# A change to a kernel

A Trainium2 kernel in raw Bass. Each change is traced through the code before it is run; then its result is given, and at the end why.

## The inputs

From the reference program:

~~~python
D_MODEL = 2048
BATCH = 1
SEQ = 256
DEPTH = 2
N_A_LAYERS = DEPTH // 2
N_B_LAYERS = DEPTH - N_A_LAYERS
Q_BLOCK = 128
ROPE_THETA = 10000.0
NORM_EPS = 1e-6
MLA_HEADS = 12
MLA_NOPE_DIM = 128
MLA_ROPE_DIM = 64
MLA_V_DIM = 128
Q_LORA_RANK = 512
KV_LORA_RANK = 512
DIFF_HEADS = 6
DIFF_HEAD_DIM = 128
DIFF_V_DIM = 2 * DIFF_HEAD_DIM
MEM_TOKENS = 256
MEM_HEADS = 4
MEM_HEAD_DIM = 128
D_FF = 5632
CONV_WIDTH = 3
A_IN_WIDTH = Q_LORA_RANK + KV_LORA_RANK + MLA_ROPE_DIM + MEM_HEADS * MEM_HEAD_DIM
B_IN_WIDTH = DIFF_HEADS * 2 * DIFF_HEAD_DIM + MEM_HEADS * MEM_HEAD_DIM
A_OUT_WIDTH = MLA_HEADS * MLA_V_DIM + MEM_HEADS * MEM_HEAD_DIM
B_OUT_WIDTH = DIFF_HEADS * DIFF_V_DIM + MEM_HEADS * MEM_HEAD_DIM
SHARED_KV_WIDTH = DIFF_HEADS * (2 * DIFF_HEAD_DIM + DIFF_V_DIM)
kernel_name = 'hybrid_mla_diffattn_yoco_convffn'
~~~

The reference program's inputs, by name, type and shape:

~~~text
x: float32 [1, 256, 2048]
mem: float32 [1, 256, 2048]
positions: int32 [1, 256]
a_attn_norm_pre: float32 [1, 2048]
a_w_in: float32 [1, 2048, 1600]
a_q_norm: float32 [1, 512]
a_w_uq: float32 [1, 512, 2304]
a_kv_norm: float32 [1, 512]
a_w_ukv: float32 [1, 512, 3072]
a_mem_norm: float32 [1, 2048]
a_w_mem_kv: float32 [1, 2048, 1024]
a_w_o: float32 [1, 2048, 2048]
a_attn_norm_post: float32 [1, 2048]
shared_kv_norm: float32 [2048]
shared_w_kv: float32 [2048, 3072]
b_attn_norm_pre: float32 [1, 2048]
b_w_in: float32 [1, 2048, 2048]
b_lambda_q1: float32 [1, 128]
b_lambda_k1: float32 [1, 128]
b_lambda_q2: float32 [1, 128]
b_lambda_k2: float32 [1, 128]
b_subln: float32 [1, 256]
b_mem_norm: float32 [1, 2048]
b_w_mem_kv: float32 [1, 2048, 1024]
b_w_o: float32 [1, 2048, 2048]
b_attn_norm_post: float32 [1, 2048]
ffn_norm_pre: float32 [2, 2048]
ffn_w_in: float32 [2, 2048, 11264]
ffn_conv_w: float32 [2, 3, 11264]
ffn_conv_b: float32 [2, 11264]
ffn_w_out: float32 [2, 5632, 2048]
ffn_norm_post: float32 [2, 2048]
~~~

## The kernel

This version passes the check below. Parts that the changes do not touch are left out, as marked.

~~~python
import math
from contextlib import ExitStack
import numpy as np
import concourse.bass as bass
from concourse import mybir
P = 128
F32 = mybir.dt.float32
F32R = mybir.dt.float32r
BF16 = mybir.dt.bfloat16
I32 = mybir.dt.int32
ALU = mybir.AluOpType
ACT = mybir.ActivationFunctionType
# ... lines 13 to 15 left out
TT = S // P
D = 2048
KC = D // P
# ... lines 19 to 23 left out
FC = F // P
EPS = 1e-6
LAMBDA_INIT = 0.8 - 0.6 * math.exp(-0.3)
THETA = 10000.0
SCALE_A = float(NOPE + RD) ** -0.5
# ... lines 29 to 35 stand in the diff
LEAD = R
DSTEPS = KC // 2
LSTEPS = LORA // P // 2
FSTEPS = FC // 2
FJ = F // 512
# ... lines 41 to 48 left out
OA, OA_T = UKV + 6 * LSTEPS, UKV_T + 6
IN0, IN0_T = OA + 4 * DSTEPS, OA_T + 4
OUT0, OUT0_T = IN0 + 2 * FJ * DSTEPS, IN0_T + 2 * FJ
SKV, SKV_T = OUT0 + 4 * FSTEPS, OUT0_T + 4
BQ, BQ_T = SKV + BH * DSTEPS, SKV_T + BH
OB, OB_T = BQ + 4 * DSTEPS, BQ_T + 4
IN1, IN1_T = OB + 4 * DSTEPS, OB_T + 4
OUT1, OUT1_T = IN1 + 2 * FJ * DSTEPS, IN1_T + 2 * FJ
STEPS = OUT1 + 4 * FSTEPS
# ... lines 58 to 69 stand in the diff
                  ("ffn_pre", 2 * KC), ("q_norm", 4), ("kv_norm", 4), ("subln", 2)):
    GAIN_ROWS[_name] = _row
    _row += _n
# ... lines 73 to 87 left out
def val(const, per, i):
    return const if i is None else i * per + const
def program(nc, x_in, mem_in, positions, inv_freq, w, vec, out):
    with ExitStack() as ctx:
        sem = lambda name: ctx.enter_context(nc.semaphore(name))
# ... lines 93 to 95 left out
        KB = 1024
        X0, XT0, RING0, KVB0, H0, M0 = 0, 16 * KB, 48 * KB, 96 * KB, 104 * KB, 192 * KB
        x = at("x", [P, TT, D], F32, X0)
# ... lines 99 to 103 left out
        y_f = at("y_f", [P, TT, D], F32, XT0)
        gain_f = at("gain_f", [P, D], F32, XT0 + 16 * KB)
# ... lines 106 to 109 left out
        mem = at("mem", [P, 2, D], F32, H0 + 64 * KB)
# ... lines 111 to 140 left out
        y_o = at("y_o", [P, TT, D], F32, H0 + 24 * KB)
        gain_o = at("gain_o", [P, D], F32, H0 + 80 * KB)
# ... lines 143 to 160 left out
        nrm = at("nrm", [P, 8], F32, m + 4288)
# ... lines 162 to 179 left out
        def gain_row(s, c):
            if s < QLAT:
                return GAIN_ROWS["a_mem" if s < MEMB else "b_mem"] + 2 * ((s - MEMA) % DSTEPS) + c
            return GAIN_ROWS["shared" if s < BQ else "b_pre"] + 2 * ((s - SKV) % DSTEPS) + c
        def gain_in_split(s):
            return s < QLAT or SKV <= s < OB
        ps = ctx.enter_context(nc.psum_tensor("ps", [P, 8, 512], F32))
# ... lines 187 to 193 left out
        out_stored = sem("out_stored")
# ... lines 195 to 197 left out
        step_used = sem("step_used")
# ... lines 199 to 201 left out
        pair_dve = sem("pair_dve")
# ... lines 203 to 210 left out
        sq_ready = sem("sq_ready")
        sq_dve = sem("sq_dve")
        ss_ready = sem("ss_ready")
# ... lines 214 to 219 stand in the diff
        rope_ready = sem("rope_ready")
        range_ready = sem("range_ready")
        trig_ready = sem("trig_ready")
# ... lines 223 to 247 left out
        def _(sp):
            def load(s, src, per=0, i=None, width=1024):
                if s >= R:
                    sp.wait_ge(lo_ready, val(s - R + 1, per, i))
                dst = w_raw[:, s % R, 0:width]
                sp.dma_start(dst.rearrange("p (c n) -> p c n", c=src.shape[1]), src)\
                    .then_inc(w_landed[s % R], 16)
            def tile(s0, name, steps, n0, per=0, i=None, width=512, first=0):
                cols = slice(n0, n0 + width) if i is None else bass.ds(n0, width)
# ... lines 257 to 270 left out
            def mem_piece(k):
                a, z = MEM_PIECES[k]
                sp.dma_start(mem[:, :, a:z], mem_in.rearrange("(t p) n -> p t n", p=P)[:, :, a:z])\
                    .then_inc(mem_landed[k], 16)
            def rope_inputs():
                sp.dma_start(lam_rows[:, :, :].rearrange("p k n -> p (k n)"),
                             vec["lambda"].partition_broadcast(P)).then_inc(rope_landed, 16)
                sp.dma_start(freq[:, :], inv_freq.partition_broadcast(P)).then_inc(rope_landed, 16)
                for t in range(TT):
                    sp.dma_start(pos_i[:, t:t + 1],
                                 positions[t * P:(t + 1) * P].rearrange("(p a) -> p a", a=1))\
                        .then_inc(rope_landed, 16)
            sp.dma_start(gain_rows[0:N_GAIN, :], vec["gains"]).then_inc(gains_landed, 16)
# ... lines 284 to 296 left out
            with sp.Fori(0, 2) as i:
                for j in range(2):
                    tile(OA + j * DSTEPS, "a_w_o", DSTEPS, i * 1024 + 512 * j, 2 * DSTEPS, i)
            for layer, s_in, s_out in ((0, IN0, OUT0), (1, IN1, OUT1)):
                if layer == 1:
                    with sp.Fori(0, BH // 2) as i:
                        for j in range(2):
                            tile(SKV + j * DSTEPS, "shared_w_kv", DSTEPS, i * 1024 + 512 * j,
                                 2 * DSTEPS, i)
                    with sp.Fori(0, 2) as i:
# ... lines 307 to 311 left out
                with sp.Fori(0, FJ) as i:
                    tile(s_in, f"ffn_w_in{layer}", DSTEPS, i * 512, 2 * DSTEPS, i)
                    tile(s_in + DSTEPS, f"ffn_w_in{layer}", DSTEPS, i * 512 + F, 2 * DSTEPS, i)
                with sp.Fori(0, 2) as i:
# ... lines 316 to 328 stand in the diff
            nc.gpsimd.memset(ident[:, :], 0.0).then_inc(pool_step, 1)
            nc.gpsimd.memset(ident_b[:, :], 0.0).then_inc(pool_step, 1)
            nc.gpsimd.memset(mask_b[:, :], 0.0).then_inc(pool_step, 1)
# ... lines 332 to 339 left out
            nc.gpsimd.memset(ones[:, :], 1.0).then_inc(consts_ready, 1)
            pool.wait_ge(tr_copied, 4)
            pool.wait_ge(trig_ready, 1)
# ... lines 343 to 356 stand in the diff
                if tile_no >= 2:
                    pe.wait_ge(pair_act, val(tile_no - 1, per, i))
                    pe.wait_ge(pair_dve, val(tile_no - 1, per, i))
            def product(s0, steps, tile_no, xhi, xlo, parts, width=512, chunks=2, per=0, i=None,
# ... lines 361 to 365 left out
                turns = [(k, [part]) for part in parts for k in early]
                turns += [(k, parts) for k in range(lead, steps - hold)]
                turns += [(k, [part]) for part in parts for k in held]
                for k, parts_now in turns:
                    single = k in early or k in held
                    part_no = parts.index(parts_now[0]) if single else None
                    if part_no in (None, 0):
                        pe.wait_ge(lo_ready, val(s0 + k + 1, per, i))
                    for step, part, semaphore, value in late:
                        if k == step and part == part_no:
                            pe.wait_ge(semaphore, value)
                    slot = (s0 + k) % R
                    for c in range(chunks):
# ... lines 379 to 383 left out
                        for mode, bank, o0, on, tok, cols in parts_now:
                            rows = RD if bank >= 4 else P
                            dst = ps[0:rows, bank if bank >= 4 else pair + bank, o0:o0 + on]
                            first = n_ch == 0 and bank not in seen
                            seen.add(bank)
# ... lines 389 to 393 left out
                            for q, (st, mv) in enumerate(pairs):
                                mm = nc.tensor.matmul(dst, st, mv, start=first and q == 0,
# ... lines 396 to 398 left out
                    if not single or parts_now[0] is parts[-1]:
                        mm.then_inc(step_used, 1)
# ... lines 401 to 406 left out
            def merged_product(s0, tile_no, base, per=0, i=None, per_t=0, late=(), after=None):
                release(tile_no, per_t, i)
                for k in range(DSTEPS):
                    pe.wait_ge(lo_ready, val(s0 + k + 1, per, i))
                    for step, semaphore, value in late:
                        if k == step:
                            pe.wait_ge(semaphore, value)
# ... lines 414 to 416 left out
                    end = k == DSTEPS - 1
# ... lines 418 to 436 left out
                    mm.then_inc(step_used, 1)
# ... lines 438 to 457 left out
            def phase_free():
                if done["N"]:
                    pe.wait_ge(tr_lo, done["N"])
# ... lines 461 to 473 left out
            def norm_transpose(src, chunks, diag_no, diag=diag):
                phase_free()
                pe.wait_ge(diag_ready, diag_no)
                for g in range(chunks // 2):
                    if g >= 4:
                        pe.wait_ge(tr_lo, done["N"] + g - 3)
# ... lines 480 to 510 left out
            def attend(items, km, vm, first_item, tiles_before):
                phase_free()
                pe.wait_ge(pair_act, tiles_before)
                pe.wait_ge(pair_dve, tiles_before)
                t0 = first_item
                def scores(t):
# ... lines 517 to 526 left out
                    else:
                        for j in range(2 if kind == "diff" else 1):
                            b = 2 * (t % 2) + j if is_b else t % 4
                            for q in range(TT):
                                dst = ps[:, b, P * q:P * q + (q + 1) * P]
# ... lines 532 to 548 left out
                def transposes(t):
# ... lines 550 to 554 left out
                    dst = ps[:, 4 + t % 2, :]
# ... lines 556 to 562 left out
                def outputs(t):
# ... lines 564 to 568 left out
                    dst = ps[:, 6 + t % 2, :]
# ... lines 570 to 650 left out
            done["N"] += DSTEPS
# ... lines 652 to 677 left out
            pe.wait_ge(tr_lo, done["N"])
# ... lines 679 to 686 left out
            def ffn_in(s_in, t_in, pieces, diag_no):
                phase_free()
                pe.wait_ge(x_piece, pieces + 1)
                for g in range(4):
# ... lines 691 to 697 stand in the diff
                done["C"] += 1
# ... lines 699 to 705 stand in the diff
                        token_row(diag_no)
                pe.wait_ge(pair_act, t_in)
                pe.wait_ge(pair_dve, t_in)
# ... lines 709 to 718 left out
            ffn_in(IN0, IN0_T, PIECES_IN0, 4)
            def skv_transposes(k, part):
                if part == 1 and k == FSTEPS - 2:
                    phase_free()
                    pe.wait_ge(x_piece, PIECES_SKV + 1)
                    for g in range(4):
                        x_transpose(g, [0]).then_inc(tr_ready, 1)
            for j in range(4):
                product(OUT0 + j * FSTEPS, FSTEPS, OUT0_T + j, hT_hi, hT_lo, n_parts(),
                        late=[(FSTEPS - 2, None, h_lo, h_count[0])] if j == 0 else (),
                        hold=HOLD if j % 2 else 0, turn_done=skv_transposes if j == 3 else None)
            skv_n = done["N"]
            done["N"] += 12
            def skv_groups(k, part):
                if part == 0 and k in (LEAD - 2, LEAD - 1):
                    a = k - LEAD + 2
                    pe.wait_ge(x_piece, PIECES_SKV + 2 + a)
                    for g in (2 * a, 2 * a + 1):
# ... lines 737 to 743 stand in the diff
            skv_tile = lambda j, **kw: product(SKV + j * DSTEPS, DSTEPS, SKV_T + j, xbT_hi, xbT_lo,
                                               n_parts(), **kw)
            c0 = groups_before(T_KB, "C")
# ... lines 747 to 772 left out
            base_n = done["N"]
# ... lines 774 to 783 left out
            done["N"] += BH
# ... lines 785 to 790 left out
        def _(act):
            n_split = [0]
            count = {"tr": 0, "std": 0, "held": 0}
            def split(s, per=0, i=None):
# ... lines 795 to 798 left out
                if s >= R:
                    act.wait_ge(step_used, val(s - R + 1, per, i))
# ... lines 801 to 821 left out
            def root(width, t0=0, t1=TT):
                count["std"] += 1
                act.wait_ge(ss_ready, count["std"])
                nc.scalar.activation(nrm[:, 2 + t0:2 + t1], nrm[:, t0:t1], ACT.Sqrt,
                                     bias=eps[:, :], scale=1.0 / width).then_inc(std_ready, 1)
# ... lines 827 to 875 left out
            def kv_epilogue(t, kT, heads, s_end):
                act.wait_ge(step_used, s_end)
                nc.scalar.activation(kT[:, heads, :].rearrange("p h s -> p (h s)"),
                                     ps[:, 2 * (t % 2), :], ACT.Copy).then_inc(pair_act, 1)
            def mem_v_epilogue(t, v, heads, s_end):
                act.wait_ge(step_used, s_end)
# ... lines 882 to 912 left out
            def latent_epilogue(k, t, s_end):
                act.wait_ge(step_used, s_end)
# ... lines 915 to 918 left out
                act.wait_ge(pair_dve, t + 1)
                squares([(lat[:, k, u, :], ssp[:, u, 0:1]) for u in range(TT)])
                root(LORA)
            def to_turn(dst, src):
                return nc.scalar.activation(dst, src, ACT.Copy).then_inc(raw_ready, 1)
            def raw_epilogue(t, width, s_end):
                act.wait_ge(step_used, s_end)
# ... lines 926 to 938 left out
            act.wait_ge(step_used, UQ)
# ... lines 940 to 946 left out
            for j in range(6):
# ... lines 948 to 950 left out
                act.wait_ge(step_used, UQ + (j + 1) * LSTEPS)
# ... lines 952 to 1016 left out
            def wide_epilogue(s0, t0, steps):
                end = s0 + 4 * steps
                load_table(ACT.Sqrt)
                for j in range(3):
                    splits_to(s0 + (j + 1) * steps + AHEAD)
                    act.wait_ge(step_used, s0 + (j + 1) * steps)
                    for u in range(TT):
                        a = nc.scalar.activation(
                            unused(2 * (j % 2) + u, 512), ps[:, 2 * ((t0 + j) % 2) + u, :],
                            ACT.Square, accum_out=ssp[:, u, j:j + 1])
                    a.then_inc(pair_act, 1)
                splits_to(end)
                def last_tile(t):
                    return nc.scalar.activation(squared[:, 512 * t:512 * (t + 1)],
                                                ps[:, 2 * ((t0 + 3) % 2) + t, :],
                                                ACT.Square, accum_out=ssp[:, t, 3:4])
                count["held"] += 2
                act.wait_ge(first_bank_done, count["held"])
                last_tile(0).then_inc(bank_squared, 1)
                root(D, 0, 1)
                return lambda: last_tile(1).then_inc(pair_act, 1)
# ... lines 1038 to 1043 stand in the diff
            def hand_over_to_ffn(last_tile, s_in, gain, pieces):
                splits_to(s_in + 3)
                act.wait_ge(step_used, s_in)
                last_tile()
                root(D, 1, 2)
                reach = {1: 4, 3: 5, 4: 6, 5: 7, 6: 8, 7: 9}
                for g in range(DSTEPS):
                    count["tr"] += 1
                    act.wait_ge(tr_ready, count["tr"])
                    for c in range(2):
                        ch = 2 * g + c
                        a = nc.scalar.activation(xT_hi[:, ch, :], ps[:, 4 + g % 4, 256 * c:256 * c + S],
                                                 ACT.Copy, scale=gcol[:, gain + ch:gain + ch + 1])
                    a.then_inc(tr_hi, 1)
# ... lines 1058 to 1064 stand in the diff
            def hand_over_to_skv(last_tile):
                def hi(g, t=None):
                    count["tr"] += 1
                    act.wait_ge(tr_ready, count["tr"])
                    tok = slice(0, S) if t is None else slice(P * t, P * (t + 1))
# ... lines 1070 to 1072 left out
                splits_to(SKV + 3)
                hi(0, 0)
                act.wait_ge(step_used, SKV)
                last_tile()
                hi(1, 0)
                root(D, 1, 2)
                hi(2, 0)
                hi(3, 0)
                splits_to(SKV + 4)
                for g in range(4):
                    hi(g, 1)
# ... lines 1084 to 1090 stand in the diff
                splits_to(s_in + CUT)
                def correction(i, j):
                    act.wait_ge(step_used, val(s_in + (j + 1) * DSTEPS, 2 * DSTEPS, i))
# ... lines 1094 to 1104 left out
                def gate(i):
                    act.wait_ge(pair_dve, val(t_in + 1, 2, i))
# ... lines 1107 to 1126 left out
            last_tile = wide_epilogue(OA, OA_T, DSTEPS)
            hand_over_to_ffn(last_tile, IN0, GAIN_ROWS["ffn_pre"], PIECES_IN0)
            ffn_epilogues(0, IN0, IN0_T, 0)
            last_tile = wide_epilogue(OUT0, OUT0_T, FSTEPS)
            hand_over_to_skv(last_tile)
            for j in range(BH):
                splits_to(SKV + (j + 1) * DSTEPS + AHEAD)
# ... lines 1134 to 1138 left out
                raw_epilogue(SKV_T + j, 256, SKV + (j + 1) * DSTEPS)
# ... lines 1140 to 1149 left out
            act.wait_ge(step_used, OB)
# ... lines 1151 to 1164 left out
            last_tile = wide_epilogue(OB, OB_T, DSTEPS)
            hand_over_to_ffn(last_tile, IN1, GAIN_ROWS["ffn_pre"] + KC, PIECES_IN1)
            ffn_epilogues(1, IN1, IN1_T, FJ)
            last_tile = wide_epilogue(OUT1, OUT1_T, FSTEPS)
            act.wait_ge(step_used, OUT1 + 4 * FSTEPS)
            last_tile()
            root(D, 1, 2)
        @blk.vector
        def _(dve):
            linked = [0]
            def link(ins, base=0):
                linked[0] += 1
# ... lines 1177 to 1183 stand in the diff
                    width = KVW
                if i is not None or s >= CHUNKED:
                    dve.wait_ge(hi_ready, val(s + 1, per, i))
                if i is None and UQ <= s < UKV:
# ... lines 1188 to 1193 left out
                if i is None and gain_in_split(s):
                    for c in range(2):
# ... lines 1196 to 1198 left out
                        d = nc.vector.scalar_tensor_tensor(
                            out=w_lo[:, s % R, cols], in0=w_raw[:, s % R, cols],
                            scalar=gcol[:, row:row + 1], in1=w_hi[:, s % R, cols].bitcast(F32),
                            op0=ALU.mult, op1=ALU.subtract)
# ... lines 1203 to 1211 left out
            def sums(parts, t0=0, t1=TT):
                nc.vector.reduce_sum(nrm[:, t0:t1], ssp[:, t0:t1, 0:parts], axis=AX)\
                    .then_inc(ss_ready, 1)
            def inverse_std(t0=0, t1=TT):
# ... lines 1216 to 1221 stand in the diff
                                                ALU.mult)
                d.then_inc(diag_ready, 1)
            def norm(parts, dst=diag):
                count["sq"] += 1
                dve.wait_ge(sq_ready, count["sq"])
                sums(parts)
                inverse_std()
                diagonal(dst)
            def split_transposes(chunks, targets, following=None, start=3):
                for g in range(chunks // 2):
                    count["N"] += 1
                    dve.wait_ge(tr_hi, count["N"])
                    for g0, hi, lo in targets:
                        for c in range(2):
                            ch = 2 * g + c
                            d = nc.vector.scalar_tensor_tensor(
                                out=lo[:, ch, :], in0=ps[:, 4 + g % 4, 256 * c:256 * c + S],
                                scalar=gcol[:, g0 + ch:g0 + ch + 1], in1=hi[:, ch, :].bitcast(F32),
                                op0=ALU.mult, op1=ALU.subtract)
                    d.then_inc(tr_lo, 1)
                    if following is not None and g >= start:
                        splits_to(following + min(g + 1, CUT))
            def angles_and_lambda():
                dve.wait_ge(rope_landed, 16 * N_ROPE)
                link(nc.vector.tensor_copy(pos_f[:, :], pos_i[:, :]))
                for t in range(TT):
                    d = nc.vector.tensor_scalar(angle[:, t, :], freq[:, :], pos_f[:, t:t + 1], None,
                                                ALU.mult)
                link(d)
                for k, quarter in ((0, 0.25), (1, 0.0)):
                    d = nc.vector.tensor_scalar(turns[:, k], angle[:, :, :], 1.0 / (2 * math.pi), quarter,
                                                ALU.mult, ALU.add)
                link(d)
                link(nc.vector.tensor_scalar(turns[:, :], turns[:, :], ROUND, ROUND, ALU.add,
                                             ALU.subtract))
                for k in range(2):
                    d = nc.vector.scalar_tensor_tensor(
                        out=rope_k[:, k], in0=turns[:, k], scalar=-TWO_PI[0], in1=angle[:, :, :],
                        op0=ALU.mult, op1=ALU.add)
# ... lines 1261 to 1272 left out
            def mem_lo(g):
                count["N"] += 1
                dve.wait_ge(tr_hi, count["N"])
# ... lines 1276 to 1282 left out
            for g in range(1, DSTEPS):
                mem_lo(g)
                if g == 4:
                    dve.wait_ge(mem_landed[len(MEM_PIECES) - 1], 16)
                    for t in range(2):
                        nc.vector.tensor_tensor_reduce(
                            out=squared[:, 1024 * t:1024 * (t + 1)], in0=mem[:, t, 1024:2048],
                            in1=mem[:, t, 1024:2048], scale=1.0, scalar=0.0, op0=ALU.mult,
                            op1=ALU.add, accum_out=ssp[:, t, 1:2]).then_inc(sq_dve, 1)
                splits_to(MEMA + g + 2)
                if g == 5:
                    dve.wait_ge(sq_dve, 2)
                    count["sq"] += 1
                    dve.wait_ge(sq_ready, count["sq"])
# ... lines 1297 to 1306 left out
            def mem_k_epilogue(t, kT, heads, s_end):
                dve.wait_ge(step_used, s_end)
                nc.vector.tensor_tensor(kT[:, heads, :],
                                        ps[:, 2 * (t % 2), :].rearrange("p (h m) -> p h m", h=2),
                                        rstd_row[:, :].unsqueeze(1).to_broadcast([P, 2, M]),
                                        ALU.mult).then_inc(pair_dve, 1)
            def v_epilogue(t, v, heads, s_end):
                dve.wait_ge(step_used, s_end)
                nc.vector.tensor_copy(v[:, :, heads, :].rearrange("p t h n -> p t (h n)"),
                                      ps[:, 2 * (t % 2) + 1, :].rearrange("p (t n) -> p t n", t=2))\
                    .then_inc(pair_dve, 1)
# ... lines 1318 to 1328 left out
            dve.wait_ge(sq_ready, count["sq"])
# ... lines 1330 to 1332 left out
            dve.wait_ge(std_ready, count["std"])
            nc.vector.reciprocal(rstd[:, :], nrm[:, 2:4]).then_inc(rstd_ready, 1)
# ... lines 1335 to 1343 left out
            def rotate(semaphore, value, row, width, c0, half, twice=False, src=None):
                dve.wait_ge(semaphore, value)
# ... lines 1346 to 1355 left out
                if not twice:
                    d.then_inc(pair_dve, 1)
# ... lines 1358 to 1367 left out
            def latent_epilogue(k, t, s_end, dst):
                dve.wait_ge(step_used, s_end)
                nc.vector.tensor_scalar(lat[:, k, 1, :], ps[:, 2 * (t % 2) + 1, :], rstd[:, 1:2], None,
                                        ALU.mult).then_inc(pair_dve, 1)
# ... lines 1372 to 1386 left out
            dve.wait_ge(step_used, UQ)
            nc.vector.tensor_copy(qmT_a[:, 2:4, :].rearrange("p h s -> p (h s)"),
                                  ps[:, 2 * (QMEM_T % 2) + 1, :]).then_inc(pair_dve, 1)
# ... lines 1390 to 1396 left out
            def attend(items, first_item, scale):
                t0 = first_item
                is_b = first_item > 0
                def maxima(t):
# ... lines 1401 to 1416 left out
                    if kind == "mem":
                        nc.vector.scalar_tensor_tensor(
                            out=m4[:, 0:n], in0=m4[:, 0:n], scalar=-1.0, in1=rstd_mem[:, :],
                            op0=ALU.mult, op1=ALU.mult).then_inc(max_ready, 1)
# ... lines 1421 to 1444 left out
                def output(t):
# ... lines 1446 to 1448 left out
                    if kind == "diff":
                        for q in range(TT):
                            d = nc.vector.tensor_scalar(
                                o_nat[:, h, q, :], src[:, VD * q:VD * (q + 1)],
                                inv_sum[:, h, q:q + 1], None, ALU.mult)
# ... lines 1454 to 1459 left out
                for t in range(len(items) + 3):
# ... lines 1461 to 1466 left out
                    if is_b and t >= len(items):
                        if t == len(items):
                            dve.wait_ge(ostd_ready, 1)
                            link(nc.vector.reciprocal(osum[:, 2, :], osum[:, 1, :]))
                        for h in range(2 * (t - len(items)), 2 * (t - len(items)) + 2):
                            rstd = osum[:, 2, 2 * h:2 * h + 2].unsqueeze(2)
                            nc.vector.tensor_tensor(o_nat[:, h], o_nat[:, h],
                                                    rstd.to_broadcast([P, TT, VD]), ALU.mult)\
                                .then_inc(on_scaled, 1)
            attend(ITEMS_A, 0, SCALE_A)
            def wide_epilogue(s0, t0, steps, y, gain):
                count["gain"] += 1
                end = s0 + 4 * steps
                for j in range(3):
                    splits_to(s0 + (j + 1) * steps + AHEAD)
                    if j == 0:
                        dve.wait_ge(gain_landed, 16 * count["gain"])
                    dve.wait_ge(pair_act, t0 + j + 1)
                    pr, cols = 2 * ((t0 + j) % 2), slice(512 * j, 512 * (j + 1))
                    nc.vector.tensor_tensor(
                        y[:, :, cols], ps[:, pr:pr + 2, :],
                        gain[:, cols].unsqueeze(1).to_broadcast([P, TT, 512]), ALU.mult)\
                        .then_inc(pair_dve, 1)
                splits_to(end)
                def last_tile(t):
                    return nc.vector.tensor_tensor(y[:, t, 1536:2048],
                                                   ps[:, 2 * ((t0 + 3) % 2) + t, :],
                                                   gain[:, 1536:2048], ALU.mult)
                count["bank"] += 1
# ... lines 1496 to 1511 stand in the diff
                sums(2)
                count["std"] += 1
                dve.wait_ge(std_ready, count["std"])
# ... lines 1515 to 1530 stand in the diff
                    dve.wait_ge(tr_hi, count["N"])
                    for c in range(2):
                        ch = 2 * g + c
                        d = nc.vector.scalar_tensor_tensor(
                            out=xT_lo[:, ch, :], in0=ps[:, 4 + g % 4, 256 * c:256 * c + S],
# ... lines 1536 to 1545 stand in the diff
                for t in range(TT):
                    d = nc.vector.tensor_scalar(diag[:, t, :], ident[:, :], rstd[:, t:t + 1], None,
                                                ALU.mult)
# ... lines 1549 to 1556 stand in the diff
                    tok = slice(0, S) if t is None else slice(P * t, P * (t + 1))
                    src = ps[:, 4 + g % 4, :].rearrange("p (c n) -> p c n", c=2)
                    ch = slice(2 * g, 2 * g + 2)
                    nc.vector.tensor_tensor(xbT_lo[:, ch, tok], src[:, :, tok],
                                            xbT_hi[:, ch, tok].bitcast(F32), ALU.subtract)\
                        .then_inc(tr_lo, 1)
                piece(*p[0])
# ... lines 1564 to 1572 stand in the diff
                splits_to(SKV + 4)
                lo(3, 0)
# ... lines 1575 to 1586 stand in the diff
                x_statistics(3)
                link(nc.vector.tensor_scalar(rstd_mem[:, :], rstd[:, :], SCALE_B, None, ALU.mult))
            def ffn_epilogues(layer, s_in, t_in, g_count):
                before = linked[0]
                def corrected(i, j):
                    dve.wait_ge(pair_act, val(t_in + j + 1, 2, i))
                    u = (u_gate, u_value)[j]
                    link(nc.vector.tensor_tensor(u[:, :, :], ps[:, 4 * j:4 * j + 4, 0:S], u[:, :, :],
                                                 ALU.add), i * 4)
                    nc.vector.tensor_tensor(u[:, :, :], u[:, :, :],
                                            rstd_row[:, :].unsqueeze(1).to_broadcast([P, 4, S]),
                                            ALU.mult).then_inc(u_ready, 1)
                def other_taps(i, j):
                    dve.wait_ge(tap_ready, val(2 * g_count + j + 1, 2, i))
                    for shift in (1, 2):
                        for m4 in range(4):
# ... lines 1603 to 1605 left out
                            d = nc.vector.scalar_tensor_tensor(
                                out=c, in0=u, scalar=conv[:, layer, 2 - shift, bass.ds(ch, 1)],
                                in1=c, op0=ALU.mult, op1=ALU.add)
                        if shift == 1:
                            link(d, i * 4)
                    d.then_inc(pair_dve, 1)
                def gate_times_value(i):
                    dve.wait_ge(pair_dve, val(t_in + 2, 2, i))
                    dve.wait_ge(gate_ready, val(g_count + 1, 1, i))
                    nc.vector.tensor_tensor(scratch[:, 1], scratch[:, 0], scratch[:, 1], ALU.mult)\
# ... lines 1616 to 1637 left out
            stage = wide_epilogue(OA, OA_T, DSTEPS, y_o, gain_o)
            hand_over_to_ffn(stage, IN0, IN0_T, GAIN_ROWS["ffn_pre"], 2,
                             groups_before(T_FFN0, "C"))
            ffn_epilogues(0, IN0, IN0_T, 0)
            hand_over_to_skv(wide_epilogue(OUT0, OUT0_T, FSTEPS, y_f, gain_f))
            for j in range(BH):
                splits_to(SKV + (j + 1) * DSTEPS + AHEAD)
                dve.wait_ge(pair_act, SKV_T + j + 1)
                pr = 2 * ((SKV_T + j) % 2)
                for t in range(TT):
                    nc.vector.tensor_scalar(v_b[:, t, j, :], ps[:, pr + t, 256:512],
                                            rstd[:, t:t + 1], None, ALU.mult)
                rotate(pair_act, SKV_T + j + 1, 512, 256, 32, HD // 2)
# ... lines 1651 to 1654 left out
            dve.wait_ge(step_used, OB)
            nc.vector.tensor_copy(qmT_b[:, 2:4, :].rearrange("p h s -> p (h s)"),
                                  ps[:, 2 * ((BQ_T + 3) % 2) + 1, :]).then_inc(pair_dve, 1)
            attend(ITEMS_B, len(ITEMS_A), SCALE_B)
            for h in range(BH):
                count["N"] += 1
                dve.wait_ge(tr_hi, count["N"])
                for c in range(2):
                    g0 = GAIN_ROWS["subln"] + c
                    d = nc.vector.scalar_tensor_tensor(
                        out=xT_lo[:, 2 * h + c, :], in0=ps[:, SUB_BANKS[h], 256 * c:256 * c + S],
                        scalar=gcol[:, g0:g0 + 1], in1=xT_hi[:, 2 * h + c, :].bitcast(F32),
                        op0=ALU.mult, op1=ALU.subtract)
                d.then_inc(tr_lo, 1)
            stage = wide_epilogue(OB, OB_T, DSTEPS, y_o, gain_o)
# ... lines 1670 to 1684 stand in the diff
        "b_lambda_k2", "b_subln", "b_mem_norm", "b_w_mem_kv", "b_w_o", "b_attn_norm_post",
        "ffn_norm_pre", "ffn_w_in", "ffn_conv_w", "ffn_conv_b", "ffn_w_out", "ffn_norm_post"]
_GAINS = ["a_attn_norm_pre", "a_mem_norm", "b_mem_norm", "b_attn_norm_pre", "shared_kv_norm",
# ... lines 1688 to 1690 left out
def build(nc, a, inv_freq, out):
# ... lines 1692 to 1697 left out
    vec = {
        "gains": a["gains"], "conv": a["conv"], "lambda": a["lambda"],
        "a_post": a["a_attn_norm_post"][0], "b_post": a["b_attn_norm_post"][0],
        "ffn_post0": a["ffn_norm_post"][0], "ffn_post1": a["ffn_norm_post"][1],
# ... lines 1702 to 1730 left out
~~~

## The check

Each version is built for the chip and then run in the instruction-level simulator with its race detector on. The run must end, and the outputs must be finite and agree with the reference within bounds. A version can fail by a data race, a semaphore race, a deadlock, NaN or inf, wrong values, a read of memory that it has not written, or a refusal by the build. The simulator fills memory that was never written with NaN and refuses most reads of bytes that still belong to an earlier tile. The race detector takes semaphore waits and drains, with what follows from them, as order. Queue order serves between TensorE's matmuls and transposes, except in the row-tile case below; on another engine it does not order a compute instruction's write after an earlier compute instruction's read, whatever the distance. It also counts as data races, when nothing orders them, two engines on one PSUM bank and 32-partition quadrant, reads included; two matmuls from different row tiles of one tiling mode into one bank and quadrant; and two Pool instructions in which different Q7 cores both read or both write the same 16 partitions, the cores being counted from each operand's start partition. A wait on an engine's compute instruction covers its earlier compute instructions. Most reads of SBUF or PSUM bytes last written under another tensor's name are refused, padding included.

## Change 1, to the kernel above

~~~diff
--- before.py
+++ after.py
@@ -29,7 +29,6 @@
 SCALE_B = float(HD) ** -0.5
 NEG = -3.0e38
 R = 4
-X_PIECES = ((0, 1024), (1024, 1536), (1536, 2048))
 HOLD = R
 AHEAD = 3
 CUT = 9
@@ -58,12 +57,9 @@
 GROUPS = [("C", 1), ("N", 8), ("C", 1), ("C", 2), ("N", 8), ("N", 2), ("N", 2), ("C", 1), ("C", 6),
           ("N", 8), ("C", 1), ("N", 12), ("C", 6), ("C", 6), ("N", 6), ("N", 8), ("C", 1)]
 T_QPE, T_FFN0, T_KB, T_QB, T_FFN1 = 8, 11, 12, 13, 17
-FFN_PIECES = ((0, 0, 1024), (0, 1024, 1536), (1, 0, 512), (1, 512, 1024), (0, 1536, 2048),
-              (1, 1024, 2048))
-SKV_PIECES = ((0, 0, 1024), (1, 0, 512), (1, 512, 1024), (0, 1024, 2048), (1, 1024, 2048))
-PIECES_IN0, PIECES_SKV = 0, len(FFN_PIECES)
-PIECES_IN1 = PIECES_SKV + len(SKV_PIECES)
-PIECES_OUT = PIECES_IN1 + len(FFN_PIECES)
+DVE_PIECES = ((0, 0, 1024), (1, 0, 512), (1, 512, 1024))
+POOL_PIECES = ((0, 1024, 2048), (1, 1024, 1536), (1, 1536, 2048))
+PIECES_IN0, PIECES_SKV, PIECES_IN1, PIECES_OUT = 0, 3, 6, 9
 GAIN_ROWS = {}
 _row = 0
 for _name, _n in (("a_pre", KC), ("a_mem", KC), ("b_mem", KC), ("b_pre", KC), ("shared", KC),
@@ -214,6 +210,8 @@
         std_ready = sem("std_ready")
         diag_ready = sem("diag_ready")
         x_piece = sem("x_piece")
+        x_pool = sem("x_pool")
+        inv_ready = sem("inv_ready")
         rstd_ready = sem("rstd_ready")
         raw_ready = sem("raw_ready")
         unrotated = sem("unrotated")
@@ -316,13 +314,12 @@
                     for j in range(2):
                         tile(s_out + j * FSTEPS, f"ffn_w_out{layer}", FSTEPS,
                              i * 1024 + 512 * j, 2 * FSTEPS, i)
-            n = len(X_PIECES)
-            for t in range(TT):
-                for k, (a, z) in enumerate(X_PIECES):
-                    sp.wait_ge(x_piece, PIECES_OUT + t * n + k + 1)
-                    sp.dma_start(out[t * P:(t + 1) * P, a:z], x[:, t, a:z])\
-                        .then_inc(out_stored, 16)
-            sp.wait_ge(out_stored, 16 * TT * n)
+            stores = ((x_piece, 1, 0, 0, 1024), (x_pool, 1, 0, 1024, 2048), (x_piece, 2, 1, 0, 1024),
+                      (x_pool, 2, 1, 1536, 2048), (x_piece, 3, 1, 1024, 1536))
+            for semaphore, value, t, a, z in stores:
+                sp.wait_ge(semaphore, PIECES_OUT + value)
+                sp.dma_start(out[t * P:(t + 1) * P, a:z], x[:, t, a:z]).then_inc(out_stored, 16)
+            sp.wait_ge(out_stored, 16 * len(stores))
         @blk.gpsimd
         def _(pool):
             nc.gpsimd.memset(eps[:, :], EPS).then_inc(eps_ready, 1)
@@ -343,14 +340,24 @@
             pool.wait_ge(lam_prod, 1)
             pool.dma_start(gain_o[:, :], vec["a_post"].partition_broadcast(P))\
                 .then_inc(gain_landed, 16)
-            for k, (name, dst, step) in enumerate((("ffn_post0", gain_f, OUT0),
-                                                   ("b_post", gain_o, OUT0),
-                                                   ("ffn_post1", gain_f, OUT1))):
-                if dst is gain_f:
-                    pool.wait_ge(step_used, step)
-                else:
-                    pool.wait_ge(step_used, SKV)
+            def gain(name, dst, step):
+                pool.wait_ge(step_used, step)
                 pool.dma_start(dst[:, :], vec[name].partition_broadcast(P)).then_inc(gain_landed, 16)
+            def pieces(no, y, tiles_done, parts=POOL_PIECES):
+                for k, (t, a, z) in enumerate(parts):
+                    pool.wait_ge(inv_ready, 2 * no + t + 1)
+                    if t == 1 and z == D:
+                        pool.wait_ge(pair_dve, tiles_done)
+                    nc.gpsimd.scalar_tensor_tensor(
+                        out=x[:, t, a:z], in0=y[:, t, a:z], scalar=nrm[:, 4 + t:5 + t],
+                        in1=x[:, t, a:z], op0=ALU.mult, op1=ALU.add).then_inc(x_pool, 1)
+            pieces(0, y_o, IN0_T)
+            gain("ffn_post0", gain_f, OUT0)
+            pieces(1, y_f, SKV_T)
+            gain("b_post", gain_o, SKV)
+            pieces(2, y_o, IN1_T)
+            gain("ffn_post1", gain_f, OUT1)
+            pieces(3, y_f, OUT1_T + 4, (POOL_PIECES[0], POOL_PIECES[2]))
         @blk.tensor
         def _(pe):
             def release(tile_no, per=0, i=None):
@@ -691,7 +698,7 @@
                     x_transpose(g, [0])
                 for g in range(4):
                     if g % 2 == 0:
-                        pe.wait_ge(x_piece, pieces + 3 + g // 2)
+                        pe.wait_ge(x_piece, pieces + 2 + g // 2)
                     x_transpose(g, [1]).then_inc(tr_ready, 1)
                 base_n = done["N"]
                 done["N"] += DSTEPS
@@ -699,7 +706,7 @@
                 tiles = lambda j, **kw: merged_product(s_in + j * DSTEPS, t_in + j, 4 * (j % 2), **kw)
                 def between(k):
                     if k == 0:
-                        pe.wait_ge(x_piece, pieces + len(FFN_PIECES))
+                        pe.wait_ge(x_pool, pieces + len(POOL_PIECES))
                     if k < 4:
                         x_transpose(4 + k, range(TT)).then_inc(tr_ready, 1)
                     if k == DSTEPS - 2:
@@ -737,7 +744,7 @@
                         x_transpose(g, [1]).then_inc(tr_ready, 1)
                 if part == 1 and k < LEAD:
                     if k == 0:
-                        pe.wait_ge(x_piece, PIECES_SKV + len(SKV_PIECES))
+                        pe.wait_ge(x_pool, PIECES_SKV + len(POOL_PIECES))
                     x_transpose(4 + k, range(TT)).then_inc(tr_ready, 1)
             kb_blocks = [rot[:, 512 * t + P * g:512 * t + P * (g + 1)]
                          for g in range(2) for t in range(TT)]
@@ -1038,6 +1045,7 @@
             def square_x(t, half, pieces):
                 if t == half == 0:
                     act.wait_ge(x_piece, pieces)
+                    act.wait_ge(x_pool, pieces)
                 cols = slice(1024 * half, 1024 * (half + 1))
                 return nc.scalar.activation(unused(2 * t + half, 1024), x[:, t, cols], ACT.Square,
                                             accum_out=ssp[:, t, half:half + 1])
@@ -1058,7 +1066,7 @@
                     if g in reach:
                         splits_to(s_in + reach[g])
                     if g >= 4:
-                        a = square_x((g - 4) // 2, g % 2, pieces + len(FFN_PIECES))
+                        a = square_x((g - 4) // 2, g % 2, pieces + len(DVE_PIECES))
                 a.then_inc(sq_ready, 1)
                 root(D)
                 copy_transposed(rstd_row[:, :], 4)
@@ -1084,7 +1092,7 @@
                 for g in range(4, DSTEPS):
                     splits_to(SKV + g + 1)
                     hi(g)
-                    a = square_x((g - 4) // 2, g % 2, PIECES_SKV + len(SKV_PIECES))
+                    a = square_x((g - 4) // 2, g % 2, PIECES_SKV + len(DVE_PIECES))
                 a.then_inc(sq_ready, 1)
                 root(D)
             def ffn_epilogues(layer, s_in, t_in, g_count):
@@ -1177,7 +1185,7 @@
                 ins.then_inc(dve_link, 1)
                 dve.wait_ge(dve_link, base + linked[0])
             n_split = [0]
-            count = {"N": 0, "sq": 0, "std": 0, "gain": 0, "bank": 0}
+            count = {"N": 0, "sq": 0, "std": 0, "gain": 0, "bank": 0, "inv": 0}
             def split(s, per=0, i=None):
                 width = 1024
                 if i is None and KVLAT <= s < QMEM:
@@ -1216,6 +1224,12 @@
                 count["std"] += 1
                 dve.wait_ge(std_ready, count["std"])
                 link(nc.vector.reciprocal(nrm[:, 4 + t0:4 + t1], nrm[:, 2 + t0:2 + t1]))
+            def inverse_shared(t):
+                count["std"] += 1
+                count["inv"] += 1
+                dve.wait_ge(std_ready, count["std"])
+                nc.vector.reciprocal(nrm[:, 4 + t:5 + t], nrm[:, 2 + t:3 + t]).then_inc(inv_ready, 1)
+                dve.wait_ge(inv_ready, count["inv"])
             def diagonal(dst, tiles=range(TT)):
                 for t in tiles:
                     d = nc.vector.tensor_scalar(dst[:, t, :], ident[:, :], nrm[:, 4 + t:5 + t], None,
@@ -1496,16 +1510,18 @@
                 dve.wait_ge(bank_squared, count["bank"])
                 sums(4, 0, 1)
                 link(last_tile(0))
-                inverse_std(0, 1)
+                inverse_shared(0)
                 def piece(t, a, z):
                     cols = slice(a, z)
                     nc.vector.scalar_tensor_tensor(
                         out=x[:, t, cols], in0=y[:, t, cols], scalar=nrm[:, 4 + t:5 + t],
                         in1=x[:, t, cols], op0=ALU.mult, op1=ALU.add).then_inc(x_piece, 1)
-                def sum_last():
+                def last_columns():
+                    dve.wait_ge(step_used, end)
+                    last_tile(1).then_inc(pair_dve, 1)
                     dve.wait_ge(pair_act, t0 + 4)
                     sums(4, 1, 2)
-                return piece, sum_last, lambda: last_tile(1).then_inc(pair_dve, 1)
+                return piece, last_columns
             def x_statistics(no):
                 count["sq"] += 1
                 dve.wait_ge(sq_ready, count["sq"])
@@ -1515,16 +1531,14 @@
                 nc.vector.reciprocal(rstd[:, :], nrm[:, 2:4]).then_inc(rstd_ready, 1)
                 dve.wait_ge(rstd_ready, no)
             def hand_over_to_ffn(stage, s_in, t_in, gain, no, copies):
-                piece, sum_last, last_tile = stage
-                p = FFN_PIECES
+                piece, last_columns = stage
+                p = DVE_PIECES
                 piece(*p[0])
                 splits_to(s_in + 2)
+                last_columns()
+                inverse_shared(1)
                 piece(*p[1])
-                sum_last()
-                inverse_std(1, 2)
                 piece(*p[2])
-                piece(*p[3])
-                last_tile()
                 reach = {1: 3, 2: 4, 3: 5, 4: 6, 5: 7, 6: 8, 7: 9}
                 for g in range(DSTEPS):
                     count["N"] += 1
@@ -1536,10 +1550,6 @@
                             scalar=gcol[:, gain + ch:gain + ch + 1], in1=xT_hi[:, ch, :].bitcast(F32),
                             op0=ALU.mult, op1=ALU.subtract)
                     d.then_inc(tr_lo, 1)
-                    if g == 1:
-                        dve.wait_ge(pair_dve, t_in)
-                        piece(*p[4])
-                        piece(*p[5])
                     if g in reach:
                         splits_to(s_in + reach[g])
                 x_statistics(no)
@@ -1549,8 +1559,8 @@
                 d.then_inc(diag_ready, 1)
                 dve.wait_ge(tr_copied, copies)
             def hand_over_to_skv(stage):
-                piece, sum_last, last_tile = stage
-                p = SKV_PIECES
+                piece, last_columns = stage
+                p = DVE_PIECES
                 def lo(g, t=None):
                     count["N"] += 1
                     dve.wait_ge(tr_hi, count["N"])
@@ -1564,9 +1574,9 @@
                 splits_to(SKV + 1)
                 lo(0, 0)
                 splits_to(SKV + 2)
-                sum_last()
+                last_columns()
                 lo(1, 0)
-                inverse_std(1, 2)
+                inverse_shared(1)
                 splits_to(SKV + 3)
                 lo(2, 0)
                 piece(*p[1])
@@ -1575,12 +1585,8 @@
                 piece(*p[2])
                 lo(0, 1)
                 lo(1, 1)
-                last_tile()
                 lo(2, 1)
                 lo(3, 1)
-                dve.wait_ge(pair_dve, SKV_T)
-                piece(*p[3])
-                piece(*p[4])
                 for g in range(4, DSTEPS):
                     splits_to(SKV + g + 1)
                     lo(g)
@@ -1670,15 +1676,12 @@
             hand_over_to_ffn(stage, IN1, IN1_T, GAIN_ROWS["ffn_pre"] + KC, 4,
                              groups_before(T_FFN1, "C"))
             ffn_epilogues(1, IN1, IN1_T, FJ)
-            piece, sum_last, last_tile = wide_epilogue(OUT1, OUT1_T, FSTEPS, y_f, gain_f)
-            for a, z in X_PIECES:
-                piece(0, a, z)
-            sum_last()
-            last_tile()
-            inverse_std(1, 2)
-            dve.wait_ge(pair_dve, OUT1_T + 4)
-            for a, z in X_PIECES:
-                piece(1, a, z)
+            piece, last_columns = wide_epilogue(OUT1, OUT1_T, FSTEPS, y_f, gain_f)
+            piece(0, 0, 1024)
+            last_columns()
+            inverse_shared(1)
+            piece(1, 0, 1024)
+            piece(1, 1024, 1536)
 _INS = ["x", "mem", "positions", "a_attn_norm_pre", "a_w_in", "a_q_norm", "a_w_uq", "a_kv_norm",
         "a_w_ukv", "a_mem_norm", "a_w_mem_kv", "a_w_o", "a_attn_norm_post", "shared_kv_norm",
         "shared_w_kv", "b_attn_norm_pre", "b_w_in", "b_lambda_q1", "b_lambda_k1", "b_lambda_q2",
~~~

### Trace

1. Hunks in order.
- Constants: `X_PIECES`, `FFN_PIECES` and `SKV_PIECES` go. `DVE_PIECES` and `POOL_PIECES` have three entries each, and the bases are 0, 3, 6, 9.
- Semaphores: `x_pool` and `inv_ready` are added.
- SP: five output stores wait on `x_piece` or `x_pool`.
- Pool: `gain` and `pieces` functions; Pool now updates `x` from `y_o`/`y_f` and `nrm`.
- PE: `ffn_in` waits become `pieces + 2 + g // 2`; two later waits move to `x_pool`.
- ACT: `square_x` also waits on `x_pool`; counts use 3.
- DVE: `count["inv"]`, `inverse_shared`; `sum_last` and `last_tile` merge into `last_columns`, which runs earlier in both handovers and the tail. DVE pieces 4 and 5 are removed.

2. Do the pieces cover `x` once? DVE: token tile 0 columns 0..1024, tile 1 columns 0..512 and 512..1024. Pool: tile 0 columns 1024..2048, tile 1 columns 1024..1536 and 1536..2048. Together that is all of both tiles. In the tail DVE adds `piece(1, 1024, 1536)` and Pool gets `(POOL_PIECES[0], POOL_PIECES[2])`, so again each column is done once.

3. Stores: `x_piece` 10, 11, 12 stand for (0, 0..1024), (1, 0..1024), (1, 1024..1536). `x_pool` 10, 11 stand for (0, 1024..2048), (1, 1536..2048). The tuple `stores` names just these, and the final wait is 16 * 5 = 80, so the output is complete.

4. PE waits for IN0 (base 0): tile 0 groups 0..3 cover columns 0..1023 and wait `x_piece` 1. Tile 1 groups 0 and 1 wait 2 (columns 0..512), groups 2 and 3 wait 3. Groups 4..7 wait `x_pool` 3. For SKV (base 3) the waits are 4, then 5 and 6, then `x_pool` 6. IN1 repeats this from base 6. Each matches its piece.

5. Can Pool read `nrm` or `y` too early? For t = 0, `inv_ready` 2*no+1 is raised by the reciprocal after `link(last_tile(0))`, and a wait on it covers the earlier `y` writes. For t = 1, 2*no+2 comes after `last_columns()`, which holds the write of y columns 1536..2048. Four handovers give eight increments, all from DVE in order, and Pool's waits are 1..8. The counts agree.

6. Can DVE overwrite `nrm[:, 4:6]` while Pool still reads it? `square_x` at t == half == 0 has `act.wait_ge(x_pool, pieces)`, with 3, 6 or 9. The ACT roots that follow feed `std_ready`, which DVE waits on before the next reciprocal. The same chain orders Pool's next read of `x` after its previous write. Both close on that `x_pool` wait.

7. Pool gain loads: `gain_landed` order is a_post, ffn_post0, b_post, ffn_post1, as `count["gain"]` expects. Thresholds stay OUT0, SKV, OUT1. Does a cycle arise? `pieces(0)` waits on `inv_ready` and `pair_dve` IN0_T only. DVE reaches both without Pool's pieces: `last_columns` needs `step_used` end and ACT's `pair_act`, and ACT's `last_tile()` comes after its splits and a wait on `step_used`. PE then waits on `x_pool`, after Pool's inputs are available. No cycle shows in the printed lines.

8. Pool operands are all SBUF, start at partition 0 and have 128 partitions, so each core keeps its own 16. A GpSimd instruction on SBUF is allowed by memory. The Trainium skill does not say whether this fused form is accepted on GpSimd.

9. The merged function is next. Before, `sum_last()` had `dve.wait_ge(pair_act, t0 + 4)`, and `last_tile(1)` came after it. Now `last_columns` runs `dve.wait_ge(step_used, end)`, then `last_tile(1).then_inc(pair_dve, 1)`, and only then `dve.wait_ge(pair_act, t0 + 4)`. What does `last_tile(1)` read? `ps[:, 2 * ((t0 + 3) % 2) + 1, :]`, a full bank on all 128 partitions.

10. Who else reads that bank then? ACT's returned lambda is `last_tile(1).then_inc(pair_act, 1)`, a Square over `ps[:, 2 * ((t0 + 3) % 2) + t, :]` with t = 1: the same bank. In `hand_over_to_ffn` ACT waits `step_used` s_in and issues it. For OA, end = OA + 4*DSTEPS = IN0 = s_in. Both engines are released by the same `step_used` value. With OA_T's parity either way the bank is 1 or 3 for both.

11. Does another edge order the two reads? DVE's prior waits are `bank_squared` (ACT's bank 0 square), `std_ready` for `root(D, 0, 1)`, and `splits_to(s_in + 2)`. ACT does all of these before its `last_tile()`: `splits_to(s_in + 3)` stands ahead of it. ACT's side waits on `step_used` only, with no `pair_dve` wait before the square. So neither read precedes the other. The only edge from the square to DVE, `pair_act` t0 + 4, is now behind the read.

12. Are two reads harmless? The PSUM page of the Trainium skill says that ScalarE read against VectorE read on one bank and quadrant raises `PSUM_COLLISION` and mostly returns wrong data. The check counts reads as a race too. Other tiles keep the order: j = 0..2 waits `pair_act` t0 + j + 1, and tile 0's last columns wait `bank_squared`. Only this access lost its wait.

13. The other sites: for SKV, DVE does `lo(0, 0)`, `splits_to(SKV + 2)`, `last_columns()`, while ACT does `hi(0, 0)`, waits `step_used` SKV and issues `last_tile()`. ACT's `hi(0,0)` is before the square, so `lo(0,0)` adds no edge. In the tail ACT waits `step_used` OUT1 + 4*FSTEPS, the same as DVE's `end`. All four sites have the pair unordered.

14. PE reuse of the bank still waits for both `pair_act` and `pair_dve`, so no PE write joins in. The values would otherwise be right in the simulator.

15. Weighing: the unordered ScalarE and VectorE reads of one PSUM bank after OA are present on every schedule and first met at the first handover. The remaining doubt is the acceptance of the Pool instruction by the build. The forecast is a data race on the PSUM bank.

Verdict before the run: it fails with a data race (chance of passing: 4 in 100).

### Result

The version was refused by the build.

~~~text
ValueError: I-1815: Engine Pool is invalid for TensorScalarPtr instruction. Must be DVE. A scalar_tensor_tensor runs only on the Vector engine (DVE), and the compiler refuses the program. Use nc.vector.scalar_tensor_tensor
  line 1706, in build: program(nc, a["x"][0], a["mem"][0], a["positions"][0], inv_freq, w, vec, out[0])
  line 323, in program: @blk.gpsimd
  line 354, in _: pieces(0, y_o, IN0_T)
  line 351, in pieces: nc.gpsimd.scalar_tensor_tensor(
~~~

## Trying a fix

The message says that a Pool `scalar_tensor_tensor` becomes TensorScalarPtr, which must run on DVE. The change moved that call from DVE's `piece` into Pool's `pieces`; line 354, `pieces(0, y_o, IN0_T)`, merely meets it first. Step 8 doubted the form without settling it. Pool must compute the same product and sum by accepted instructions: a `tensor_tensor` multiply by the broadcast `nrm` column, in place in Pool's own columns of `y`, then an add into `x`. Cores do not order these two, so a counted semaphore must stand between them. The refusal came before simulation and hid steps 9 to 13: both engines read the last PSUM bank after `step_used` reaches `end`. DVE must wait for `pair_act` `t0 + 4` before `last_tile(1)`; one edit in `last_columns` mends all four sites.

~~~diff
--- before.py
+++ after.py
@@ -213,4 +213,5 @@
         x_pool = sem("x_pool")
         inv_ready = sem("inv_ready")
+        pool_scaled = sem("pool_scaled")
         rstd_ready = sem("rstd_ready")
         raw_ready = sem("raw_ready")
@@ -349,7 +350,11 @@
                     if t == 1 and z == D:
                         pool.wait_ge(pair_dve, tiles_done)
-                    nc.gpsimd.scalar_tensor_tensor(
-                        out=x[:, t, a:z], in0=y[:, t, a:z], scalar=nrm[:, 4 + t:5 + t],
-                        in1=x[:, t, a:z], op0=ALU.mult, op1=ALU.add).then_inc(x_pool, 1)
+                    nc.gpsimd.tensor_tensor(
+                        y[:, t, a:z], y[:, t, a:z],
+                        nrm[:, 4 + t:5 + t].to_broadcast([P, z - a]), ALU.mult)\
+                        .then_inc(pool_scaled, 1)
+                    pool.wait_ge(pool_scaled, len(POOL_PIECES) * no + k + 1)
+                    nc.gpsimd.tensor_tensor(x[:, t, a:z], x[:, t, a:z], y[:, t, a:z], ALU.add)\
+                        .then_inc(x_pool, 1)
             pieces(0, y_o, IN0_T)
             gain("ffn_post0", gain_f, OUT0)
@@ -1518,7 +1523,6 @@
                         in1=x[:, t, cols], op0=ALU.mult, op1=ALU.add).then_inc(x_piece, 1)
                 def last_columns():
-                    dve.wait_ge(step_used, end)
+                    dve.wait_ge(pair_act, t0 + 4)
                     last_tile(1).then_inc(pair_dve, 1)
-                    dve.wait_ge(pair_act, t0 + 4)
                     sums(4, 1, 2)
                 return piece, last_columns
~~~

Pool keeps its share of the update through plain `tensor_tensor` calls. The `pool_scaled` waits run 1 to 9, then 10 and 11, one per multiply. The columns scaled in `y` are read by no DVE piece, and `x_pool` on the add covers the multiply. ACT's square needs nothing from `last_columns`, so the moved wait closes no cycle. Left-out aliases of `y_o`, `y_f` and `nrm`, and the broadcast form on Pool, remain the risk. Chance of passing: 80 in 100.

The patched version passed the check.

The pass confirms that Pool accepts both `tensor_tensor` forms, the multiply with a broadcast operand included, and that the patched order is clean in the simulator; it was not run on a chip. The patch cures the refusal and keeps Pool's share of the update. It gives up the fused instruction, and DVE's last columns now follow ACT's square. That the order of change 1 in `last_columns` would have failed is not proven, since no run tested that hunk alone. The sentence "Cores do not order these two" in the try is too broad. The hazard that the GPSIMD page of the Trainium skill gives is a read of partitions that a different core wrote, and here each core reads back only its own 16 partitions. The `pool_scaled` wait gives the add a counted order after the multiply; no run tested the patch without it.

## Why change 1 failed

The rule comes from the message: a `scalar_tensor_tensor` runs only on the Vector engine, whatever memory its operands lie in. Before the change the same update of `x` was issued by `nc.vector.scalar_tensor_tensor` in DVE's `piece`, which kept it legal. All operands of the Pool form are in SBUF, so it is the engine that the build objects to.

On a chip. The build refuses this version, so no program exists and nothing reaches a chip.

The trace in hindsight. Step 8 had the deciding line in hand. It checked memory and partitions, then left open whether the fused form is accepted on GpSimd. Step 15 reduced this to "The remaining doubt" and ranked a race above it, though a refusal at build precedes any race. The printed code showed the form only on `nc.vector` until this change put it on `nc.gpsimd`; that was a strong hint, and the rule itself comes from the message.

Steps 9 to 13 named a second fault, which the refusal kept from being run. By the printed lines nothing orders the two reads, and the patched version puts DVE's `pair_act` wait back in front of its read. Step 15's "present on every schedule" holds for the missing order; an overlap in time need not occur. Step 1's "DVE pieces 4 and 5 are removed" is short for `hand_over_to_ffn`, where the calls with `p[3]`, `p[4]` and `p[5]` all go; in `hand_over_to_skv` those with `p[3]` and `p[4]` go. Step 14's "The values would otherwise be right in the simulator" was not run for the version with change 1 alone.

To carry over. When a change moves an instruction from the Vector engine to Pool, settle first whether Pool accepts that instruction form, apart from memory and partitions, and rank an unsettled form ahead of any race. `scalar_tensor_tensor` is Vector only.
